# A change to a kernel

A Trainium2 kernel in raw Bass. Each change is traced through the code before it is run; then its result is given, and at the end why.

## The inputs

From the reference program:

~~~python
D_MODEL = 1024
BATCH = 1
SEQ = 256
DEPTH = 2
GRID_W = 64
CTX_LEN = 256
N_MIXERS = 2
NORM_EPS = 1e-6
N_MOD = 6
SSD_D_INNER = 2 * D_MODEL
SSD_HEAD_DIM = 64
SSD_N_HEADS = SSD_D_INNER // SSD_HEAD_DIM
SSD_N_GROUPS = 4
SSD_D_STATE = 128
SSD_CONV = 5
SSD_CHUNK = 128
SSD_CONV_DIM = SSD_D_INNER + 2 * SSD_N_GROUPS * SSD_D_STATE
SSD_IN_DIM = SSD_D_INNER + SSD_CONV_DIM + 2 * SSD_N_HEADS
ATT_HEAD_DIM = 64
ATT_Q_HEADS = D_MODEL // ATT_HEAD_DIM
ATT_KV_HEADS = 4
ATT_GROUP = ATT_Q_HEADS // ATT_KV_HEADS
ATT_Q_BLOCK = 128
ATT_SCALE = ATT_HEAD_DIM ** -0.5
ROPE_THETA = 10000.0
ATT_QKV_DIM = (ATT_Q_HEADS + 2 * ATT_KV_HEADS) * ATT_HEAD_DIM
MOE_GROUPS = 4
MOE_EXPERTS_PER_GROUP = 8
MOE_EXPERTS = MOE_GROUPS * MOE_EXPERTS_PER_GROUP
MOE_TOP_K = 2
MOE_D_FF = D_MODEL // 2
MOE_ROW_BLOCK = 256
N_SSD_LAYERS = (DEPTH + 1) // 2
N_ATT_LAYERS = DEPTH // 2
kernel_name = "hybrid_ssd_gqa_hmoe_dit"
~~~

The reference program's inputs, by name, type and shape:

~~~text
x: float32 [1, 256, 1024]
c: float32 [1, 1024]
ctx: float32 [1, 256, 1024]
c_ctx: float32 [1024]
mod_w: float32 [2, 1024, 6144]
mod_b: float32 [2, 6144]
norm1_g: float32 [2, 1024]
norm2_g: float32 [2, 1024]
ssd_w_in: float32 [1, 1024, 5184]
ssd_conv_w: float32 [1, 5, 3072]
ssd_conv_b: float32 [1, 3072]
ssd_dt_bias: float32 [1, 2, 32]
ssd_a_log: float32 [1, 2, 32]
ssd_d: float32 [1, 32]
ssd_norm_g: float32 [1, 2048]
ssd_w_out: float32 [1, 2048, 1024]
att_w_qkv: float32 [1, 1024, 1536]
att_q_gain: float32 [1, 64]
att_k_gain: float32 [1, 64]
att_w_o: float32 [1, 1024, 1024]
moe_w_group: float32 [2, 1024, 4]
moe_b_group: float32 [2, 4]
moe_w_router: float32 [2, 1024, 32]
moe_b_router: float32 [2, 32]
moe_w_gate: float32 [2, 32, 1024, 512]
moe_w_up: float32 [2, 32, 1024, 512]
moe_w_down: float32 [2, 32, 512, 1024]
~~~

## The kernel

This version passes the check below. Parts that the changes do not touch are left out, as marked.

~~~python
from contextlib import ExitStack
import numpy as np
import concourse.bass as bass
from concourse import mybir
ALU = mybir.AluOpType
ACT = mybir.ActivationFunctionType
AX = mybir.AxisListType.X
F32 = mybir.dt.float32
I32 = mybir.dt.int32
U32 = mybir.dt.uint32
P = 128
D = 1024
KD = D // P
SEQ = 256
NT = 2 * SEQ // P
# ... lines 16 to 19 left out
COLS = 512
MODU = NMOD * D // COLS
MODC = 4 * COLS
MODG = NMOD * D // MODC
DI = 2048
HEADS, HD, GROUPS, NS = 32, 64, 4, 128
HG = HEADS // GROUPS
TAPS = 5
XBC = DI + 2 * GROUPS * NS
NCH = XBC // P
GW = DI // GROUPS
QH, KVH = 16, 4
E, EG, EPG, F = 32, 4, 8, 512
BR = 64
C_ID, C_LE, C_GT, C_GE, C_LT, C_ONE, C_IOTA = (i * P for i in range(7))
# ... lines 35 to 41 left out
C_N = C_PICK + 8
SKIP = 8192
def overflow_blocks(tokens):
    return (2 * tokens - 1) // BR
def consts_array():
# ... lines 47 to 50 left out
    for half, w, r in np.ndindex(2, 2, 2):
        pick[32 * (2 * w + half) + r, half, w, r] = 1
    e = np.broadcast_to(np.arange(E)[None], (P, E))
    half, row = np.divmod(np.arange(P)[:, None], BR)
    to = 2 * (np.arange(E)[None] * BR + row) + half - SKIP
    return np.concatenate([*parts, tok, e, e * BR, np.zeros((P, P)), row, to, pick.reshape(P, 8)], 1).astype(np.float32)
def rope_array():
    half = HD // 2
# ... lines 59 to 64 left out
def hybrid_block(nc, a, out):
    ctx = ExitStack()
    with ctx:
        def sem(name):
            return ctx.enter_context(nc.semaphore(name))
        def sb(name, shape, dt=F32):
            return ctx.enter_context(nc.sbuf_tensor(name, shape, dt))
        def dram(name, shape):
            return nc.dram_tensor(name, shape, F32, kind="Internal").ap()
        RING3 = 3 * SLOT
        mem = sb("mem", [P, RING3 + 38912])
        def region(at, size, pattern=None, parts=P, **dims):
            v = mem[0:parts, at:at + size]
            return v.rearrange(pattern, **dims) if pattern else v
        A0 = RING3
        A_XROW, A_AT, A_BCT, A_Y, A_H, A_WORK = A0, A0 + 8192, A0 + 12288, A0 + 18432, A0 + 26624, A0 + 30720
        ring_at = [0, SLOT, 2 * SLOT, A0, A0 + SLOT, A0 + 2 * SLOT]
        consts = sb("consts", [P, C_N])
        smalls = sb("smalls", [P, 512])
        sm_at = [0]
        def small(size, pattern=None, **dims):
            v = smalls[:, sm_at[0]:sm_at[0] + size]
            sm_at[0] += size
            assert sm_at[0] <= 512
            return v.rearrange(pattern, **dims) if pattern else v
        ident = consts[:, C_ID:C_ID + P]
# ... lines 91 to 96 stand in the diff
        for u in range(XBC // COLS):
            mine, other = (0, 2) if u % 2 == 0 else (2, 0)
# ... lines 99 to 101 left out
        U_EARLY = {unit: n for n, unit in enumerate(early)}
        U_Z = len(early)
        U_WOUT = U_Z + 4
# ... lines 105 to 111 left out
        order6 = [order3[(first6 - U_Z + j) % 3] for j in range(3)] + [3, 4, 5]
        def slot_of(n):
            if n < U_Z:
                return early_slots[n]
            return order3[(n - U_Z) % 3] if n < first6 else order6[(n - first6) % 6]
# ... lines 117 to 126 left out
        z_mm = sem("z_mm")
# ... lines 128 to 155 left out
        def unit(n, pattern="p (k n) -> p k n", **dims):
            dims = dims or {"k": KD}
            at = ring_at[slot_of(n)]
            return mem[:, at:at + SLOT].rearrange(pattern, **dims)
        def unit_wait(eng, n):
            eng.wait_ge(ring_in[slot_of(n)], 16 * use_of[n])
# ... lines 162 to 200 left out
        mhalf = small(4)
# ... lines 202 to 207 left out
        def bc(v, axis, n):
            v = v.unsqueeze(axis)
            return v.to_broadcast([n if i == axis else m for i, m in enumerate(v.shape)])
        def link(dve, ins):
            chain[0] += 1
            ins.then_inc(dve_chain, 1)
            dve.wait_ge(dve_chain, chain[0])
        mrow = region(A_Y, 1024, "p (b n) -> p b n", b=2)
        mbias = region(A_Y + 1024, 1024, "p (b n) -> p b n", b=2)
        NG = 2 * MODG
        mod_zero = sem("mod_zero")
        mod_ev = sem("mod_ev")
# ... lines 220 to 273 left out
        xin = region(A_H, NT * D, "p (t d) -> p t d", t=NT)
        xn = [region(at, 4096, "p (t d) -> p t d", t=NT) for at in (A_Y + 4096, A_WORK)]
        aT = [region(at, 4096, "p (k n) -> p k n", k=KD) for at in (A_AT, A_BCT + 6144)]
# ... lines 277 to 353 left out
        def norm1_pe(pe, l):
            if l:
                pe.wait_ge(moe_out, 1)
            for i in range(8):
                s, kp = divmod(i, 4)
# ... lines 359 to 364 left out
                for kk in range(2):
                    for t in range(2):
                        c = kk * SEQ + t * P
                        tp = nc.tensor.transpose(psum[N1B[i % 6]][:, c:c + P], xn[l][:, 2 * s + t, 2 * kp + kk::KD],
                                                 ident)
                tp.then_inc(n1_tp, 1)
        def mod_cols_pe(pe):
            pe.wait_ge(mod_ev, 1)
            for k in range(KD):
                for half in range(2):
                    mm = nc.tensor.matmul(psum[6][64 * half:64 * half + 64, 4 * k:4 * k + 4], lhsT=mrow[:, 0, k::KD],
# ... lines 376 to 382 stand in the diff
        PADW = SEQ + TAPS - 1
        cin = region(A_WORK, 4 * PADW, "p (b s n) -> p b s n", b=2, s=2)
        cacc = region(A_WORK + 1040, 1024, "p (b n) -> p b n", b=2)
        cxT = region(A_WORK + 2064, 1024, "p (b n) -> p b n", b=2)
        convw = region(A_WORK + 3088, NCH * TAPS, "p (c j) -> p c j", c=NCH)
        convb = region(A_WORK + 3208, NCH)
        wdt = region(A_Y + 3072, KD * 64, "p (k n) -> p k n", k=KD)
        sw_in = sem("sw_in")
        cv_pad = sem("cv_pad")
        cv_in = sem("cv_in")
        cv_out = sem("cv_out")
        cv_silu = sem("cv_silu")
        cv_tp = sem("cv_tp")
        cv_row = sem("cv_row")
        DECAYS_AT = 3
        NROW = 20
        def conv_pe(pe):
            def transposes(c):
                pe.wait_ge(cv_silu, c + 1)
                if c >= 2:
                    pe.wait_ge(cv_row, c - 1)
                for t in range(NT):
                    src = cxT[:, c % 2, t * P:(t + 1) * P] if c < 16 else BT[:, c - 16, t * P:(t + 1) * P]
                    tp = nc.tensor.transpose(psum[4 + c % 2][:, t * P:(t + 1) * P], src, ident)
# ... lines 407 to 410 left out
            for c in range(NCH):
                if c == DECAYS_AT:
                    decay_pe(pe)
                if c % 4 == 0:
                    unit_wait(pe, U_EARLY["xbc", c // 4])
                w = unit(U_EARLY["xbc", c // 4])
                if c >= 2:
                    pe.wait_ge(cv_in, c - 1)
                for k in range(KD):
                    mm = nc.tensor.matmul(psum[c % 2][:, :], lhsT=w[:, k, (c % 4) * P:(c % 4 + 1) * P],
                                          rhs=aT[0][:, k, :], start=(k == 0), stop=(k == KD - 1))
                mm.then_inc(cv_mm, 1)
                if 2 <= c < NROW + 2:
                    transposes(c - 2)
                mod_pe(pe, mod_after(c))
        def conv_act(act):
            act.wait_ge(cv_pad, 2)
# ... lines 428 to 433 stand in the diff
                        act.wait_ge(cv_out, c - 1)
                    nc.scalar.activation(cin[:, c % 2, :, 2:2 + SEQ], psum[c % 2][:, :].rearrange(
                        "p (s n) -> p s n", s=2), ACT.Copy).then_inc(cv_in, 1)
                if 1 <= c < NCH + 1:
                    d = c - 1
                    act.wait_ge(cv_out, d + 1)
                    if 2 <= d < 16:
                        act.wait_ge(cv_tp, d - 1)
                    to = cxT[:, d % 2, :] if d < 16 else BT[:, d - 16, :] if d < 20 else CT[:, d - 20, :]
                    nc.scalar.activation(to, cacc[:, d % 2, :], ACT.Silu, bias=convb[:, d:d + 1]).then_inc(cv_silu, 1)
# ... lines 444 to 450 stand in the diff
            for b in range(2):
                nc.vector.memset(cin[:, b, :, :], 0.0).then_inc(cv_pad, 1)
            dve.wait_ge(sw_in, 16 * 5)
            for c in range(NCH):
                if c == DECAYS_AT:
                    decay_dve(dve)
                dve.wait_ge(cv_in, c + 1)
                if c >= 2:
                    dve.wait_ge(cv_silu, c - 1)
# ... lines 460 to 465 left out
                        link(dve, st)
                st.then_inc(cv_out, 1)
# ... lines 468 to 474 stand in the diff
        dtb = region(A_WORK + 5632, 64)
        alog = region(A_WORK + 5696, 64)
        nega = region(A_WORK + 5760, 64)
        dt_mm = sem("dt_mm")
        dt_x = sem("dt_x")
        dt_u = sem("dt_u")
        dt_w = sem("dt_w")
        dt_l = sem("dt_l")
# ... lines 483 to 488 stand in the diff
            for t in range(NT):
                for k in range(KD):
                    mm = nc.tensor.matmul(psum[7][:, t * 64:(t + 1) * 64], lhsT=aT[0][:, k, t * P:(t + 1) * P],
                                          rhs=wdt[:, k, :], start=(k == 0), stop=(k == KD - 1))
            mm.then_inc(dt_mm, 1)
        def dt_dve(dve):
            x, r, w, m, u, lg = tmp6
            dve.wait_ge(dt_mm, 1)
            link(dve, nc.vector.tensor_tensor(x.rearrange("p (t n) -> p t n", t=NT),
                                              psum[7][:, 0:256].rearrange("p (t n) -> p t n", t=NT),
                                              bc(dtb, 1, NT), ALU.add))
# ... lines 500 to 510 left out
            link(dve, nc.vector.tensor_tensor(w, w, u, ALU.mult))
# ... lines 512 to 521 stand in the diff
            x, r, w, m, u, lg = tmp6
            act.wait_ge(sw_in, 16 * 5)
            nc.scalar.activation(nega, alog, ACT.Exp).then_inc(dt_u, 1)
            act.wait_ge(dt_x, 1)
            nc.scalar.activation(u, w, ACT.Exp, scale=-1.0).then_inc(dt_u, 1)
            act.wait_ge(dt_w, 1)
            nc.scalar.activation(lg, w, ACT.Ln).then_inc(dt_l, 1)
        def decay_act(act):
            for d in range(2):
                act.wait_ge(ex_mm, d + 1)
                nc.scalar.activation(EX[:, d].rearrange("p t w h -> p (t w h)"), psum[7][:, 0:384],
                                     ACT.Exp).then_inc(ex_ev, 1)
        def decay_pe(pe):
# ... lines 535 to 563 stand in the diff
        sc_y = sem("sc_y")
# ... lines 565 to 700 stand in the diff
        gn_ms = sem("gn_ms")
        gn_rs = sem("gn_rs")
        gn_y = sem("gn_y")
# ... lines 704 to 828 stand in the diff
        mA = region(M0 + 2048, 2048, "p (s d) -> p s d", s=2)
# ... lines 830 to 835 left out
        NR = EG + E
# ... lines 837 to 910 left out
        def norm2_pool(pool, l):
# ... lines 912 to 918 stand in the diff
            mod_wait(pool, NG if l else MODG)
            for s in range(ns):
                pool.dma_start(mA[:, s, :], mod_dram[l, s:s + 1, 4 * D:5 * D].to_broadcast([P, D])).then_inc(n2_in, 16)
                pool.dma_start(mB[:, s, :], mod_dram[l, s:s + 1, 3 * D:4 * D].to_broadcast([P, D])).then_inc(n2_in, 16)
            pool.dma_start(gain2, a["norm2_g"][l:l + 1, :].to_broadcast([P, D])).then_inc(n2_in, 16)
            pool.dma_start(wrt[:, :, 0:EG], a["moe_w_group"][l].rearrange("(p k) n -> p k n", k=KD)).then_inc(n2_in, 16)
            pool.dma_start(wrt[:, :, EG:], a["moe_w_router"][l].rearrange("(p k) n -> p k n", k=KD)).then_inc(n2_in, 16)
            pool.dma_start(brt[:, 0:EG], a["moe_b_group"][l:l + 1, :].to_broadcast([P, EG])).then_inc(n2_in, 16)
            pool.dma_start(brt[:, EG:], a["moe_b_router"][l:l + 1, :].to_broadcast([P, E])).then_inc(n2_in, 16)
            pool.wait_ge(n2_ms, l + 1)
            nc.gpsimd.tensor_tensor(rstd[:, :], ms[:, :], mhalf[:, :], ALU.pow).then_inc(n2_rstd, 1)
            for s in range(ns):
                pool.dma_start(gate2[:, s, :], mod_dram[l, s:s + 1, 5 * D:6 * D].to_broadcast([P, D])).then_inc(n2_g2, 16)
        N2_IN = [16 * 9, 16 * 16]
        def norm2_act(act, l):
            nt, t0 = tiles[l], base_t[l]
            for t in range(nt):
                mixer_done(act, l, t)
                if t == 0 and l == 0:
                    act.wait_ge(gn_tp, 16)
# ... lines 939 to 952 left out
        def norm2_pe(pe, l):
# ... lines 954 to 958 left out
            def logits(t):
# ... lines 960 to 962 left out
                for k in range(KD):
                    mm = nc.tensor.matmul(psum[6][:, t * NR:(t + 1) * NR], lhsT=fT[:, t % 2, k, :], rhs=wrt[:, k, :],
                                          start=(k == 0), stop=(k == KD - 1))
                mm.then_inc(rt_lg, 1)
            for t in range(nt):
                pe.wait_ge(n2_f, t0 + t + 1)
                for half in range(2):
                    if t >= 1:
                        pe.wait_ge((n2_ea, n2_ed)[half], t0 + t)
                    for k in range(4):
                        tp = nc.tensor.transpose(psum[4 + half][:, k * P:(k + 1) * P], frow[:, t % 2, 4 * half + k::KD],
# ... lines 974 to 1113 left out
        HF = F // 2
# ... lines 1115 to 1503 left out
            def turn(i):
                pe.wait_ge(at_p, i + 1)
                if i >= 2:
                    pe.wait_ge(at_pe, i - 1)
                for k in range(NT):
                    tp = nc.tensor.transpose(psum[2 + i % 2][:, k * P:(k + 1) * P], prob[:, i % 2, k * P:(k + 1) * P], ident)
                tp.then_inc(at_pt, 1)
# ... lines 1511 to 1573 left out
        def attn_dve(dve):
# ... lines 1575 to 1614 left out
            def evac(i):
                dve.wait_ge(at_pt, i + 1)
                if i >= 2:
                    dve.wait_ge(at_pv, i - 1)
                V.tensor_copy(probT[:, i % 2].rearrange("p k n -> p (k n)"), psum[2 + i % 2][:, :]).then_inc(at_pe, 1)
# ... lines 1620 to 1637 left out
            for i in range(2 * NTL):
                u, t = divmod(i, NTL)
                cs = slice(u * COLS, (u + 1) * COLS)
# ... lines 1641 to 1666 left out
        def _(sp):
# ... lines 1668 to 1670 left out
            for n in range(U_MOE[0]):
                load_unit(sp, n)
                if n == U_Z + 2:
# ... lines 1674 to 1680 left out
            for t in range(NTL):
                sp.wait_ge(cb_x, NT + t + 1)
                sp.dma_start(out[0, t * P:(t + 1) * P, :], xin[:, t, :]).then_inc(out_st, 16)
            sp.wait_ge(out_st, 16 * NTL)
        @block.gpsimd
        def _(pool):
            pool.dma_start(xin[:, 0:2, :], a["x"][0].rearrange("(t p) d -> p t d", p=P)).then_inc(x_in, 16)
            pool.dma_start(xin[:, 2:4, :], a["ctx"][0].rearrange("(t p) d -> p t d", p=P)).then_inc(x_in, 16)
            pool.dma_start(wdt, a["ssd_w_in"][0, :, DI + XBC:].rearrange("(p k) n -> p k n", k=KD)).then_inc(sw_in, 16)
            pool.dma_start(convw, a["conv_w"]).then_inc(sw_in, 16)
# ... lines 1691 to 1696 stand in the diff
            norm1_pool(pool, 0)
# ... lines 1698 to 1704 stand in the diff
            norm1_rstd_pool(pool, 1)
            attn_pool(pool)
# ... lines 1707 to 1709 left out
        def _(act):
            act.wait_ge(s_c, 32)
            for r in range(2):
                nc.scalar.activation(silu_c[:, :, r], craw[:, r, :], ACT.Silu).then_inc(s_silu_c, 1)
            norm1_square_act(act, 0)
            norm1_act(act, 0)
# ... lines 1716 to 1722 stand in the diff
            norm1_act(act, 1)
            attn_act(act)
# ... lines 1725 to 1727 left out
        def _(pe):
# ... lines 1729 to 1732 left out
            scan_pe(pe)
# ... lines 1734 to 1760 left out
~~~

## The check

Each version is built for the chip and then run in the instruction-level simulator with its race detector on. The run must end, and the outputs must be finite and agree with the reference within bounds. A version can fail by a data race, a semaphore race, a deadlock, NaN or inf, wrong values, a read of memory that it has not written, or a refusal by the build. The simulator fills memory that was never written with NaN and refuses most reads of bytes that still belong to an earlier tile.

## Change 1, to the kernel above

~~~diff
--- before.py
+++ after.py
@@ -91,6 +91,7 @@
         psum = [ctx.enter_context(nc.psum_tensor(f"bank{i}", [P, COLS], F32)) for i in range(8)]
         mod_dram = dram("mod_dram", [2, 2, NMOD * D])
         f_dram = dram("f_dram", [NT * P, D])
+        ac_dram = dram("ac_dram", [2, NT, GROUPS, HG * P])
         MOD_FIRST = 4
         early = [("mod", q) for q in range(MOD_FIRST)]
         early_slots = [1, 2, 0, 1]
@@ -376,7 +377,7 @@
                                           rhs=consts[:, C_PICK + 4 * half:C_PICK + 4 * half + 4], start=True, stop=True,
                                           skip_group_check=True)
             mm.then_inc(n1_mc, 1)
-        xrow = region(A_XROW, 8192, "p (t c) -> p t c", t=NT)
+        xrow = region(A_XROW, 8192, "p (g t c) -> p g t c", g=GROUPS, t=NT)
         BT = region(A_BCT, 2048, "p (g n) -> p g n", g=GROUPS)
         CT = region(A_BCT + 2048, 2048, "p (g n) -> p g n", g=GROUPS)
         Brow = region(A_BCT + 4096, 2048, "p (t g n) -> p t g n", t=NT, g=GROUPS)
@@ -428,6 +429,11 @@
             for c in range(NCH + 3):
                 if c == DECAYS_AT:
                     decay_act(act)
+                if c == DECAYS_AT + 1:
+                    for d in range(2):
+                        act.wait_ge(ex_ac, d + 1)
+                        act.dma_start(ac_dram[d].rearrange("t g (r n) -> (t g r) n", r=HG), acT[:, d, :]).then_inc(
+                            ac_st, 16)
                 if c < NCH:
                     act.wait_ge(cv_mm, c + 1)
                     if c >= 2:
@@ -444,7 +450,7 @@
                 if 3 <= c < NROW + 3:
                     d = c - 3
                     act.wait_ge(cv_tp, d + 1)
-                    to = xrow[:, :, d * P:(d + 1) * P] if d < 16 else Brow[:, :, d - 16, :]
+                    to = xrow[:, d // 4, :, d % 4 * P:(d % 4 + 1) * P] if d < 16 else Brow[:, :, d - 16, :]
                     nc.scalar.activation(to, psum[4 + d % 2][:, :].rearrange("p (t n) -> p t n", t=NT),
                                          ACT.Copy).then_inc(cv_row, 1)
         def conv_dve(dve):
@@ -468,7 +474,9 @@
                 mod_dve(dve, mod_after(c))
         dtT = A_WORK + 6144
         dt = region(dtT, 256, "p (t d h) -> p t d h", t=NT, d=2)
-        dtA = region(dtT + 256, 256, "p (t d h) -> p t d h", t=NT, d=2)
+        dtA = region(dtT + 256, 256, "p (d t h) -> p d t h", t=NT, d=2)
+        acol = region(A_Y + 7168, 256, "p (d t h) -> p d t h", t=NT, d=2)
+        acT = region(A_Y + 7424, 256, "p (d n) -> p d n", d=2)
         EX = region(dtT + 512, 768, "p (d t w h) -> p d t w h", d=2, t=NT, w=3)
         wend = region(dtT + 1280, 256, "p (d t h) -> p d t h", d=2, t=NT)
         tmp6 = [region(A_WORK + 4096 + 256 * i, 256) for i in range(6)]
@@ -483,6 +491,8 @@
         dt_A = sem("dt_A")
         ex_mm = sem("ex_mm")
         ex_ev = sem("ex_ev")
+        ex_ac = sem("ex_ac")
+        ac_st = sem("ac_st")
         wend_ok = sem("wend_ok")
         def dt_pe(pe):
             pe.wait_ge(sw_in, 16 * 5)
@@ -512,10 +522,14 @@
             dtf = dt.rearrange("p t d h -> p (t d h)")
             link(dve, nc.vector.tensor_tensor(dtf, w, r, ALU.add))
             link(dve, nc.vector.tensor_scalar(nega, nega, -1.0, None, ALU.mult))
-            nc.vector.tensor_tensor(dtA.rearrange("p t d h -> p t (d h)"), dt.rearrange("p t d h -> p t (d h)"),
-                                    bc(nega, 1, NT), ALU.mult).then_inc(dt_A, 1)
+            nc.vector.tensor_tensor(dtA.rearrange("p d t h -> p t d h"), dt,
+                                    bc(nega.rearrange("p (d h) -> p d h", d=2), 1, NT), ALU.mult).then_inc(dt_A, 1)
         def decay_dve(dve):
-            dve.wait_ge(ex_ev, 2)
+            for d in range(2):
+                dve.wait_ge(ex_ev, d + 1)
+                rows = psum[7][:, 0:384].rearrange("p (t w h) -> p t w h", t=NT, w=3)
+                nc.vector.tensor_copy(acol[:, d], rows[:, :, 0, :])
+                nc.vector.tensor_copy(acT[:, d, :], psum[7][:, 384:512]).then_inc(ex_ac, 1)
             for d in range(2):
                 nc.vector.tensor_tensor(wend[:, d], EX[:, d, :, 1, :], dt[:, :, d, :], ALU.mult).then_inc(wend_ok, 1)
         def dt_act(act):
@@ -535,29 +549,47 @@
             pe.wait_ge(dt_A, 1)
             for d in range(2):
                 if d:
-                    pe.wait_ge(ex_ev, 1)
+                    pe.wait_ge(ex_ac, 1)
                 upto, after = ((C_LE, C_GT), (C_GE, C_LT))[d]
                 for t in range(NT):
                     for w, c in enumerate((upto, after, C_ONE)):
                         at = (t * 3 + w) * HEADS
                         mm = nc.tensor.matmul(psum[7][:, at:at + HEADS], lhsT=consts[:, c:c + P],
-                                              rhs=dtA[:, t, d, :], start=True, stop=True)
+                                              rhs=dtA[:, d, t, :], start=True, stop=True)
+                mm = nc.tensor.matmul(psum[7][:, 384:512], lhsT=dtA[:, d].rearrange("p t h -> p (t h)"),
+                                      rhs=consts[:, upto:upto + P], start=True, stop=True)
                 mm.then_inc(ex_mm, 1)
-        y = region(A_Y, 8192, "p (t c) -> p t c", t=NT)
-        h = region(A_H, 4096, "p (d g n) -> p d g n", d=2, g=GROUPS)
-        RU = region(A_WORK, 2048, "p (b r n) -> p b r n", b=2, r=HG)
-        EB = region(A_WORK + 2048, 2048, "p (b r n) -> p b r n", b=2, r=HG)
+        y = region(A_WORK, 4096, "p (b t n) -> p b t n", b=2, t=NT)
         xdt = region(A_WORK + 4096, 1024, "p (b r n) -> p b r n", b=2, r=HG)
         xw = region(A_WORK + 5120, 1024, "p (b r n) -> p b r n", b=2, r=HG)
-        cbm = sb("cbm", [P, P])
         ytmp = region(A_WORK + 7680, COLS)
+        zs = region(A_Y, 1024, "p (b n) -> p b n", b=2)
+        xd = region(A_Y + 1024, 1024, "p (b r n) -> p b r n", b=2, r=HG)
+        acB = region(A_Y + 2048, 2048, "p (b r n) -> p b r n", b=2, r=HG)
+        EB = region(A_Y + 4096, 2048, "p (b r n) -> p b r n", b=2, r=HG)
+        h = region(A_Y + 6144, 1024, "p (d n) -> p d n", d=2)
+        cbm = region(A_Y + 7680, 512, "p (t d n) -> p t d n", t=2, d=2)
+        yT = region(A_XROW, 8192, "p (c n) -> p c n", c=16)
+        otmp = region(A_WORK + 4096, 1024, "p (b n) -> p b n", b=2)
+        gate1 = region(A_BCT, 2048, "p (s d) -> p s d", s=2)
+        dskip = small(HEADS)
+        ngain = small(16)
+        gss = small(16, "p (g t) -> p g t", g=GROUPS)
+        gms = small(16, "p (g t) -> p g t", g=GROUPS)
+        grs = small(16, "p (g t) -> p g t", g=GROUPS)
         STEPS = [(0, 2), (1, 3), (0, 3), (1, 2), (0, 0), (1, 1), (0, 1), (1, 0)]
-        ITEMS = [(d, t, g, s) for s, (d, t) in enumerate(STEPS) for g in range(GROUPS)]
-        sc_ru = sem("sc_ru")
+        FIRST = (0, 1, 4, 5)
+        SK, NH = len(STEPS), len(STEPS) - 2
+        NI = GROUPS * SK
+        ZT = [3, 2, 1, 0]
+        GATED = {2: 0, 3: 1, 6: 2, 7: 3}
+        sc_in = sem("sc_in")
+        sc_ac = [sem(f"sc_ac{i}") for i in range(2)]
         sc_xdt = sem("sc_xdt")
         sc_xw = sem("sc_xw")
+        sc_xd = sem("sc_xd")
+        sc_cb = sem("sc_cb")
         sc_seg = sem("sc_seg")
-        sc_cb = sem("sc_cb")
         sc_e = sem("sc_e")
         sc_cbm = sem("sc_cbm")
         sc_mix = sem("sc_mix")
@@ -565,136 +597,7 @@
         sc_st = sem("sc_st")
         sc_yev = sem("sc_yev")
         sc_h = sem("sc_h")
-        NI = len(ITEMS)
-        NST = NI - 2 * GROUPS
-        def heads(v, g):
-            return v[:, g * HG:(g + 1) * HG]
-        def scan_pool(pool):
-            pool.wait_ge(cv_row, NROW)
-            pool.wait_ge(cv_silu, NCH)
-            pool.wait_ge(wend_ok, 2)
-            for i, (d, t, g, s) in enumerate(ITEMS):
-                b = i % 2
-                x_g = xrow[:, t, g * GW:(g + 1) * GW].rearrange("p (r n) -> p r n", r=HG)
-                if i >= 2:
-                    pool.wait_ge(sc_seg, i - 1)
-                tri = (C_LE, C_GE)[d]
-                nc.gpsimd.tensor_tensor(RU[:, b], bc(heads(dtA[:, t, d], g), 2, P), bc(consts[:, tri:tri + P], 1, HG),
-                                        ALU.mult).then_inc(sc_ru, 1)
-                if i >= 2:
-                    pool.wait_ge(sc_y, i - 1)
-                nc.gpsimd.tensor_tensor(xdt[:, b], x_g, bc(heads(dt[:, t, d], g), 2, HD), ALU.mult).then_inc(sc_xdt, 1)
-                if i < NST:
-                    if i >= 2:
-                        pool.wait_ge(sc_st, i - 1)
-                    nc.gpsimd.tensor_tensor(xw[:, b], x_g, bc(heads(wend[:, d, t], g), 2, HD), ALU.mult).then_inc(
-                        sc_xw, 1)
-        def scan_pe(pe):
-            def head(i):
-                d, t, g, s = ITEMS[i]
-                b = i % 2
-                pe.wait_ge(sc_ru, i + 1)
-                if i >= 2:
-                    pe.wait_ge(sc_e, 2 * (i - 1))
-                c = (C_GT, C_LT)[d]
-                for q in range(2):
-                    mm = nc.tensor.matmul(psum[2 * b + q][:, :], lhsT=consts[:, c:c + P],
-                                          rhs=RU[:, b, 4 * q:4 * q + 4, :].rearrange("p r n -> p (r n)"),
-                                          start=True, stop=True)
-                mm.then_inc(sc_seg, 1)
-                if i >= 1:
-                    pe.wait_ge(sc_cbm, i)
-                nc.tensor.matmul(psum[4][:, 0:P], lhsT=BT[:, g, t * P:(t + 1) * P], rhs=CT[:, g, t * P:(t + 1) * P],
-                                 start=True, stop=True).then_inc(sc_cb, 1)
-            pe.wait_ge(cv_silu, NCH)
-            pe.wait_ge(cv_row, NROW)
-            pe.wait_ge(ex_ev, 2)
-            pe.wait_ge(mod_ev, NG)
-            pe.wait_ge(cv_in, NCH)
-            head(0)
-            for i, (d, t, g, s) in enumerate(ITEMS):
-                if i + 1 < NI:
-                    head(i + 1)
-                b = i % 2
-                pe.wait_ge(sc_mix, i + 1)
-                pe.wait_ge(sc_xdt, i + 1)
-                if i >= 1:
-                    pe.wait_ge(sc_yev, i)
-                if s >= 2:
-                    pe.wait_ge(sc_h, i - 8 + 1)
-                    nc.tensor.matmul(psum[6][:, :], lhsT=CT[:, g, t * P:(t + 1) * P], rhs=h[:, d, g, :],
-                                     start=True, stop=True)
-                for r in range(HG):
-                    mm = nc.tensor.matmul(psum[5][:, r * HD:(r + 1) * HD], lhsT=EB[:, b, r, :], rhs=xdt[:, b, r, :],
-                                          start=True, stop=True)
-                mm.then_inc(sc_y, 1)
-                if i < NST:
-                    pe.wait_ge(sc_xw, i + 1)
-                    if i >= 1:
-                        pe.wait_ge(sc_h, i)
-                    nc.tensor.matmul(psum[7][:, :], lhsT=Brow[:, t, g, :],
-                                     rhs=xw[:, b].rearrange("p r n -> p (r n)"), start=True, stop=True).then_inc(
-                        sc_st, 1)
-        def scan_act(act):
-            for i in range(NI):
-                b = i % 2
-                act.wait_ge(sc_seg, i + 1)
-                if i >= 2:
-                    act.wait_ge(sc_y, i - 1)
-                for q in range(2):
-                    nc.scalar.activation(EB[:, b, 4 * q:4 * q + 4, :].rearrange("p r n -> p (r n)"),
-                                         psum[2 * b + q][:, :], ACT.Exp).then_inc(sc_e, 1)
-        def scan_dve(dve):
-            def tail(i):
-                d, t, g, s = ITEMS[i]
-                first = s in (0, 1, 4, 5)
-                y_g = y[:, t, g * GW:(g + 1) * GW]
-                dve.wait_ge(sc_y, i + 1)
-                if s < 2:
-                    nc.vector.tensor_copy(y_g, psum[5][:, :]).then_inc(sc_yev, 1)
-                else:
-                    link(dve, nc.vector.tensor_tensor(ytmp.rearrange("p (r n) -> p r n", r=HG),
-                                                      psum[6][:, :].rearrange("p (r n) -> p r n", r=HG),
-                                                      bc(heads(EX[:, d, t, 0], g), 2, HD), ALU.mult))
-                    nc.vector.tensor_tensor(y_g if first else ytmp, ytmp, psum[5][:, :],
-                                            ALU.add).then_inc(sc_yev, 1)
-                    dve.wait_ge(sc_yev, i + 1)
-                    if not first:
-                        link(dve, nc.vector.tensor_tensor(y_g, y_g, ytmp, ALU.add))
-                if i < NST:
-                    dve.wait_ge(sc_st, i + 1)
-                    if s < 2:
-                        nc.vector.tensor_copy(h[:, d, g, :], psum[7][:, :]).then_inc(sc_h, 1)
-                    else:
-                        hv = h[:, d, g, :].rearrange("p (r n) -> p r n", r=HG)
-                        link(dve, nc.vector.tensor_tensor(hv, hv, bc(heads(EX[:, d, t, 2], g), 2, HD), ALU.mult))
-                        nc.vector.tensor_tensor(h[:, d, g, :], h[:, d, g, :], psum[7][:, :], ALU.add).then_inc(sc_h, 1)
-            for i, (d, t, g, s) in enumerate(ITEMS):
-                b = i % 2
-                dve.wait_ge(sc_cb, i + 1)
-                if i >= 1:
-                    dve.wait_ge(sc_mix, i)
-                m = (C_LE, C_GE)[d]
-                nc.vector.tensor_tensor(cbm[:, :], psum[4][:, 0:P], consts[:, m:m + P], ALU.mult).then_inc(sc_cbm, 1)
-                dve.wait_ge(sc_cbm, i + 1)
-                dve.wait_ge(sc_e, 2 * i + 2)
-                nc.vector.tensor_tensor(EB[:, b], EB[:, b], bc(cbm[:, :], 1, HG), ALU.mult).then_inc(sc_mix, 1)
-                if i >= 1:
-                    tail(i - 1)
-            tail(NI - 1)
-        yT = region(A_XROW, 8192, "p (c n) -> p c n", c=16)
-        zs = region(A_WORK, 1024, "p (b n) -> p b n", b=2)
-        dskip = region(A_WORK + 1024, HEADS)
-        ngain = region(A_WORK + 1056, 16)
-        gss = region(A_WORK + 1072, 16, "p (g t) -> p g t", g=GROUPS)
-        gms = region(A_WORK + 1088, 16, "p (g t) -> p g t", g=GROUPS)
-        grs = region(A_WORK + 1104, 16, "p (g t) -> p g t", g=GROUPS)
-        gjunk = region(A_WORK + 4096, NT * COLS, "p (t n) -> p t n", t=NT)
-        otmp = region(A_WORK + 2048, 1024, "p (b n) -> p b n", b=2)
-        gate1 = region(A_BCT, 2048, "p (s d) -> p s d", s=2)
         fin_in = sem("fin_in")
-        fin_xd = sem("fin_xd")
-        fin_add = sem("fin_add")
         z_silu = sem("z_silu")
         z_mul = sem("z_mul")
         gn_ss = sem("gn_ss")
@@ -704,125 +607,280 @@
         gn_tp = sem("gn_tp")
         gn_T = sem("gn_T")
         m1_x = sem("m1_x")
-        def finish_pool(pool):
-            pool.wait_ge(sc_mix, NI)
-            pool.wait_ge(sc_xdt, NI)
-            pool.dma_start(dskip, a["ssd_d"].to_broadcast([P, HEADS])).then_inc(fin_in, 16)
-            pool.dma_start(ngain, a["norm_cols"]).then_inc(fin_in, 16)
-            pool.wait_ge(fin_in, 32)
-            for t in range(NT):
-                xv = xrow[:, t, :].rearrange("p (r n) -> p r n", r=HEADS)
-                nc.gpsimd.tensor_tensor(xv, xv, bc(dskip, 2, HD), ALU.mult).then_inc(fin_xd, 1)
-            pool.wait_ge(sc_y, NI)
-            pool.wait_ge(sc_h, NST)
-            for s, name in enumerate(("x", "ctx")):
-                pool.dma_start(xin[:, 2 * s:2 * s + 2, :], a[name][0].rearrange("(t p) d -> p t d", p=P)).then_inc(
-                    fin_in, 16)
+        def heads(v, g):
+            return v[:, g * HG:(g + 1) * HG]
+        def firsts(i):
+            g, k = divmod(i, SK)
+            return 4 * g + sum(f < k for f in FIRST)
+        def scan_pool(pool):
+            pool.wait_ge(wend_ok, 2)
+            pool.wait_ge(sc_in, 32)
+            for i in range(NI):
+                g, k = divmod(i, SK)
+                d, t = STEPS[k]
+                b = i % 2
+                if k == 0:
+                    pool.wait_ge(cv_row, 4 * (g + 1))
+                x_g = xrow[:, g, t, :].rearrange("p (r n) -> p r n", r=HG)
+                if i >= 2:
+                    pool.wait_ge(sc_y, i - 1)
+                nc.gpsimd.tensor_tensor(xdt[:, b], x_g, bc(heads(dt[:, t, d], g), 2, HD), ALU.mult).then_inc(sc_xdt, 1)
+                if k < NH:
+                    n = NH * g + k
+                    if n >= 2:
+                        pool.wait_ge(sc_st, n - 1)
+                    nc.gpsimd.tensor_tensor(xw[:, n % 2], x_g, bc(heads(wend[:, d, t], g), 2, HD), ALU.mult).then_inc(
+                        sc_xw, 1)
+                if k in FIRST:
+                    if i >= 4:
+                        pool.wait_ge(sc_yev, i - 3)
+                    nc.gpsimd.tensor_tensor(xd[:, firsts(i) % 2], x_g, bc(heads(dskip, g), 2, HD), ALU.mult).then_inc(
+                        sc_xd, 1)
+                if k == 1 and g:
+                    grs_pool(pool, g - 1)
+            pool.wait_ge(sc_cb, 4 * GROUPS)
+            for s in range(2):
                 pool.dma_start(gate1[:, s, :], mod_dram[0, s:s + 1, 2 * D:3 * D].to_broadcast([P, D])).then_inc(
                     fin_in, 16)
-            for g in range(GROUPS):
-                pool.wait_ge(gn_ms, g + 1)
-                nc.gpsimd.tensor_tensor(grs[:, g, :], gms[:, g, :], mhalf[:, :], ALU.pow).then_inc(gn_rs, 1)
+            grs_pool(pool, GROUPS - 1)
+        def grs_pool(pool, g):
+            pool.wait_ge(gn_ms, g + 1)
+            nc.gpsimd.tensor_tensor(grs[:, g, :], gms[:, g, :], mhalf[:, :], ALU.pow).then_inc(gn_rs, 1)
+        def scan_pe(pe):
+            def gate(n, part):
+                g = n // NT
+                if part == 0:
+                    if n % NT == 0:
+                        unit_wait(pe, U_Z + g)
+                    if n >= 2:
+                        pe.wait_ge(z_silu, n - 1)
+                w = unit(U_Z + g)
+                t = ZT[n % NT]
+                for k in range(4 * part, 4 * part + 4):
+                    mm = nc.tensor.matmul(psum[n % 2][:, :], lhsT=aT[0][:, k, t * P:(t + 1) * P], rhs=w[:, k, :],
+                                          start=(k == 0), stop=(k == KD - 1))
+                if part:
+                    mm.then_inc(z_mm, 1)
+            def cb(i):
+                g, k = divmod(i, SK)
+                t = STEPS[k][1]
+                if k == 0:
+                    pe.wait_ge(cv_silu, 20 + g + 1)
+                n = firsts(i)
+                if n:
+                    pe.wait_ge(sc_cbm, n)
+                nc.tensor.matmul(psum[4][:, 0:P], lhsT=BT[:, g, t * P:(t + 1) * P], rhs=CT[:, g, t * P:(t + 1) * P],
+                                 start=True, stop=True).then_inc(sc_cb, 1)
+            pe.wait_ge(cv_in, NCH)
+            pe.wait_ge(ex_ev, 2)
+            for i in range(NI):
+                g, k = divmod(i, SK)
+                d, t = STEPS[k]
+                b = i % 2
+                if i == 0:
+                    cb(0)
+                gate(i // 2, k % 2)
+                if (i + 1) % SK in FIRST and i + 1 < NI:
+                    cb(i + 1)
+                if i >= 1:
+                    pe.wait_ge(sc_yev, i)
+                if k >= 2:
+                    pe.wait_ge(sc_h, NH * g + k - 1)
+                    nc.tensor.matmul(psum[6][:, :], lhsT=CT[:, g, t * P:(t + 1) * P], rhs=h[:, d, :],
+                                     start=True, stop=True)
+                pe.wait_ge(sc_mix, i + 1)
+                pe.wait_ge(sc_xdt, i + 1)
+                for r in range(HG):
+                    mm = nc.tensor.matmul(psum[5][:, r * HD:(r + 1) * HD], lhsT=EB[:, b, r, :], rhs=xdt[:, b, r, :],
+                                          start=True, stop=True)
+                mm.then_inc(sc_y, 1)
+                if k < NH:
+                    n = NH * g + k
+                    if k == 0:
+                        pe.wait_ge(cv_row, 16 + g + 1)
+                    pe.wait_ge(sc_xw, n + 1)
+                    if n >= 1:
+                        pe.wait_ge(sc_h, n)
+                    nc.tensor.matmul(psum[7][:, :], lhsT=Brow[:, t, g, :],
+                                     rhs=xw[:, n % 2].rearrange("p r n -> p (r n)"), start=True, stop=True).then_inc(
+                        sc_st, 1)
+                if g and k >= 4:
+                    turn(pe, g - 1, k - 4)
+        def turn(pe, g, q):
+            i = 4 * g + q
+            if q == 0:
+                pe.wait_ge(gn_y, NT * (g + 1))
+            if i >= 2:
+                pe.wait_ge(gn_T, i - 1)
+            for t in range(NT):
+                tp = nc.tensor.transpose(psum[2 + i % 2][:, t * P:(t + 1) * P], y[:, g % 2, t, q * P:(q + 1) * P], ident)
+            tp.then_inc(gn_tp, 1)
+        WB = [0, 1, 4, 5, 6, 7, 2, 3]
         def finish_pe(pe):
-            def gate(g):
-                unit_wait(pe, U_Z + g)
-                w = unit(U_Z + g)
-                for t in range(NT):
-                    i = NT * g + t
-                    if i >= 2:
-                        pe.wait_ge(z_silu, i - 1)
-                    for k in range(KD):
-                        mm = nc.tensor.matmul(psum[i % 2][:, :], lhsT=aT[0][:, k, t * P:(t + 1) * P], rhs=w[:, k, :],
-                                              start=(k == 0), stop=(k == KD - 1))
-                    mm.then_inc(z_mm, 1)
-            def turn(g):
-                pe.wait_ge(gn_y, NT * (g + 1))
-                for q in range(4):
-                    i = 4 * g + q
-                    if i >= 2:
-                        pe.wait_ge(gn_T, i - 1)
-                    for t in range(NT):
-                        tp = nc.tensor.transpose(psum[2 + i % 2][:, t * P:(t + 1) * P],
-                                                 y[:, t, g * GW + q * P:g * GW + (q + 1) * P], ident)
-                    tp.then_inc(gn_tp, 1)
-            pe.wait_ge(sc_e, 2 * NI)
-            gate(0)
-            for g in range(GROUPS):
-                if g + 1 < GROUPS:
-                    gate(g + 1)
-                turn(g)
-            pe.wait_ge(gn_T, 16)
-            pe.wait_ge(z_silu, 16)
-            pe.wait_ge(sc_yev, NI)
-            pe.wait_ge(sc_h, NST)
+            pe.wait_ge(z_silu, NT * GROUPS)
+            pe.wait_ge(sc_cbm, 4 * GROUPS)
+            pe.wait_ge(gn_T, 12)
             for n in range(4):
                 half, part = divmod(n, 2)
+                if n == 1:
+                    for q in range(4):
+                        turn(pe, GROUPS - 1, q)
+                    pe.wait_ge(gn_T, 16)
                 unit_wait(pe, U_WOUT + n)
                 w = unit(U_WOUT + n)
                 for t in range(NT):
+                    if n == 0 and t == 3:
+                        pe.wait_ge(sc_yev, NI)
+                    if n == 2 and t == 0:
+                        pe.wait_ge(sc_h, NH * GROUPS)
                     for c in range(8):
-                        mm = nc.tensor.matmul(psum[4 - 4 * half + t][:, :], lhsT=yT[:, 8 * part + c, t * P:(t + 1) * P],
+                        mm = nc.tensor.matmul(psum[WB[4 * half + t]][:, :], lhsT=yT[:, 8 * part + c, t * P:(t + 1) * P],
                                               rhs=w[:, c, :], start=(part == 0 and c == 0), stop=(part == 1 and c == 7))
                     mm.then_inc(wout_mm, 1)
-        def finish_act(act):
-            def square(g):
-                act.wait_ge(z_mul, NT * (g + 1))
-                if g:
-                    act.wait_ge(gn_ss, NT * g)
-                for t in range(NT):
-                    nc.scalar.activation(gjunk[:, t], y[:, t, g * GW:(g + 1) * GW], ACT.Square,
-                                         accum_out=gss[:, g, t:t + 1]).then_inc(gn_ss, 1)
-            def evac(g):
-                for i in range(4 * g, 4 * g + 4):
-                    act.wait_ge(gn_tp, i + 1)
-                    nc.scalar.activation(yT[:, i, :], psum[2 + i % 2][:, :], ACT.Identity,
-                                         scale=ngain[:, i:i + 1]).then_inc(gn_T, 1)
-            act.wait_ge(fin_in, 32)
-            act.wait_ge(sc_mix, NI)
-            act.wait_ge(sc_seg, NI)
-            for g in range(GROUPS):
-                for t in range(NT):
-                    i = NT * g + t
-                    act.wait_ge(z_mm, i + 1)
+        def scan_act(act):
+            def load(i):
+                g, k = divmod(i, SK)
+                d, t = STEPS[k]
+                act.dma_start(acB[:, i % 2].rearrange("p r n -> p (r n)"),
+                              ac_dram[d, t, g:g + 1, :].to_broadcast([P, HG * P])).then_inc(sc_ac[i % 2], 16)
+            def silu(n):
+                act.wait_ge(z_mm, n + 1)
+                if n >= 2:
+                    act.wait_ge(z_mul, n - 1)
+                    act.wait_ge(gn_ss, n - 1)
+                nc.scalar.activation(zs[:, n % 2, :], psum[n % 2][:, :], ACT.Silu).then_inc(z_silu, 1)
+            def square(n):
+                g, t = n // NT, ZT[n % NT]
+                act.wait_ge(z_mul, n + 1)
+                nc.scalar.activation(zs[:, n % 2, :], y[:, g % 2, t, :], ACT.Square,
+                                     accum_out=gss[:, g, t:t + 1]).then_inc(gn_ss, 1)
+            def evac(i):
+                g = i // 4
+                act.wait_ge(sc_xdt, SK * (g + 1))
+                act.wait_ge(sc_xw, NH * (g + 1))
+                act.wait_ge(sc_xd, 4 * (g + 1))
+                act.wait_ge(gn_tp, i + 1)
+                nc.scalar.activation(yT[:, i, :], psum[2 + i % 2][:, :], ACT.Identity,
+                                     scale=ngain[:, i:i + 1]).then_inc(gn_T, 1)
+            act.wait_ge(ac_st, 32)
+            act.wait_ge(cv_tp, 16)
+            act.wait_ge(sc_in, 32)
+            act.wait_ge(dt_mm, 1)
+            for i in range(2):
+                load(i)
+            for i in range(NI + 3):
+                g, k = divmod(i, SK)
+                if i < NI:
+                    d, t = STEPS[k]
+                    b = i % 2
+                    act.wait_ge(sc_ac[b], 16 * (i // 2 + 1))
                     if i >= 2:
-                        act.wait_ge(z_mul, i - 1)
-                    nc.scalar.activation(zs[:, i % 2, :], psum[i % 2][:, :], ACT.Silu).then_inc(z_silu, 1)
-                if g == 0:
-                    act.wait_ge(fin_add, NT)
-                square(g)
-                if g >= 1:
-                    evac(g - 1)
-            evac(GROUPS - 1)
-        def finish_dve(dve):
-            for t in range(NT):
-                dve.wait_ge(fin_xd, t + 1)
-                nc.vector.tensor_tensor(y[:, t, :], y[:, t, :], xrow[:, t, :], ALU.add).then_inc(fin_add, 1)
-            dve.wait_ge(fin_add, NT)
-            def mul(g):
-                for t in range(NT):
-                    i = NT * g + t
-                    dve.wait_ge(z_silu, i + 1)
-                    y_g = y[:, t, g * GW:(g + 1) * GW]
-                    nc.vector.tensor_tensor(y_g, y_g, zs[:, i % 2, :], ALU.mult).then_inc(z_mul, 1)
-            def norm(g):
+                        act.wait_ge(sc_y, i - 1)
+                    for r in range(HG):
+                        hd = g * HG + r
+                        seg = nc.scalar.activation(EB[:, b, r, :], acB[:, b, r, :], ACT.Relu, scale=-1.0,
+                                                   bias=acol[:, d, t, hd:hd + 1])
+                    seg.then_inc(sc_seg, 1)
+                    act.wait_ge(sc_seg, i + 1)
+                    if i + 2 < NI:
+                        load(i + 2)
+                    nc.scalar.activation(EB[:, b].rearrange("p r n -> p (r n)"), EB[:, b].rearrange("p r n -> p (r n)"),
+                                         ACT.Exp, scale=-1.0).then_inc(sc_e, 1)
+                if i >= 2 and i % 2 == 0 and i // 2 - 1 < NT * GROUPS:
+                    silu(i // 2 - 1)
+                for kk, j in GATED.items():
+                    if i >= kk + 3 and (i - kk - 3) % SK == 0:
+                        square(4 * ((i - kk - 3) // SK) + j)
+                if g and k in (6, 7):
+                    evac(4 * (g - 1) + k - 6)
+                if g >= 2 and k in (0, 1):
+                    evac(4 * (g - 2) + k + 2)
+            for i in range(12, 16):
+                evac(i)
+        def scan_dve(dve):
+            def masks(i):
+                k = i % SK
+                n = firsts(i)
+                tb = STEPS[k][1] % 2
+                dve.wait_ge(sc_cb, n + 1)
+                if i >= 2:
+                    dve.wait_ge(sc_mix, i)
+                for d, m in enumerate((C_LE, C_GE)):
+                    op = nc.vector.tensor_tensor(cbm[:, tb, d, :], psum[4][:, 0:P], consts[:, m:m + P], ALU.mult)
+                op.then_inc(sc_cbm, 1)
+                dve.wait_ge(sc_cbm, n + 1)
+            def mix(i):
+                d, t = STEPS[i % SK]
+                b = i % 2
+                if i % SK in FIRST:
+                    masks(i)
+                dve.wait_ge(sc_e, i + 1)
+                nc.vector.tensor_tensor(EB[:, b], EB[:, b], bc(cbm[:, t % 2, d, :], 1, HG), ALU.mult).then_inc(
+                    sc_mix, 1)
+            def tail(i):
+                g, k = divmod(i, SK)
+                d, t = STEPS[k]
+                y_g = y[:, g % 2, t, :]
+                n = firsts(i)
+                if k in FIRST and g >= 2:
+                    dve.wait_ge(gn_tp, 4 * (g - 1))
+                dve.wait_ge(sc_y, i + 1)
+                if k < 2:
+                    dve.wait_ge(sc_xd, n + 1)
+                    nc.vector.tensor_tensor(y_g, psum[5][:, :], xd[:, n % 2].rearrange("p r n -> p (r n)"),
+                                            ALU.add).then_inc(sc_yev, 1)
+                else:
+                    link(dve, nc.vector.tensor_tensor(ytmp.rearrange("p (r n) -> p r n", r=HG),
+                                                      psum[6][:, :].rearrange("p (r n) -> p r n", r=HG),
+                                                      bc(heads(EX[:, d, t, 0], g), 2, HD), ALU.mult))
+                    if k in FIRST:
+                        link(dve, nc.vector.tensor_tensor(ytmp, ytmp, psum[5][:, :], ALU.add))
+                        dve.wait_ge(sc_xd, n + 1)
+                        nc.vector.tensor_tensor(y_g, ytmp, xd[:, n % 2].rearrange("p r n -> p (r n)"),
+                                                ALU.add).then_inc(sc_yev, 1)
+                    else:
+                        nc.vector.tensor_tensor(ytmp, ytmp, psum[5][:, :], ALU.add).then_inc(sc_yev, 1)
+                        dve.wait_ge(sc_yev, i + 1)
+                        link(dve, nc.vector.tensor_tensor(y_g, y_g, ytmp, ALU.add))
+                if k < NH:
+                    dve.wait_ge(sc_st, NH * g + k + 1)
+                    if k < 2:
+                        nc.vector.tensor_copy(h[:, d, :], psum[7][:, :]).then_inc(sc_h, 1)
+                    else:
+                        hv = h[:, d, :].rearrange("p (r n) -> p r n", r=HG)
+                        link(dve, nc.vector.tensor_tensor(hv, hv, bc(heads(EX[:, d, t, 2], g), 2, HD), ALU.mult))
+                        nc.vector.tensor_tensor(h[:, d, :], h[:, d, :], psum[7][:, :], ALU.add).then_inc(sc_h, 1)
+                if k in GATED:
+                    n = 4 * g + GATED[k]
+                    dve.wait_ge(z_silu, n + 1)
+                    nc.vector.tensor_tensor(y_g, y_g, zs[:, n % 2, :], ALU.mult).then_inc(z_mul, 1)
+            def mean(g):
                 dve.wait_ge(gn_ss, NT * (g + 1))
                 nc.vector.tensor_scalar(gms[:, g, :], gss[:, g, :], 1.0 / GW, EPS, ALU.mult, ALU.add).then_inc(gn_ms, 1)
+            def norm(g):
                 dve.wait_ge(gn_rs, g + 1)
                 for t in range(NT):
-                    y_g = y[:, t, g * GW:(g + 1) * GW]
+                    y_g = y[:, g % 2, t, :]
                     nc.vector.tensor_scalar(y_g, y_g, grs[:, g, t:t + 1], None, ALU.mult).then_inc(gn_y, 1)
-            mul(0)
-            for g in range(GROUPS):
-                norm(g)
-                if g + 1 < GROUPS:
-                    mul(g + 1)
-            dve.wait_ge(fin_in, 16 * 6)
+            mix(0)
+            for i in range(NI):
+                g, k = divmod(i, SK)
+                if i + 1 < NI:
+                    mix(i + 1)
+                tail(i)
+                if g and k == 1:
+                    mean(g - 1)
+                if g and k == 2:
+                    norm(g - 1)
+            mean(GROUPS - 1)
+            norm(GROUPS - 1)
+        def finish_dve(dve):
+            dve.wait_ge(fin_in, 32)
             for i in range(2 * NT):
                 half, t = divmod(i, NT)
                 cs = slice(half * COLS, (half + 1) * COLS)
                 dve.wait_ge(wout_mm, 2 * NT * half + NT + t + 1)
-                link(dve, nc.vector.tensor_tensor(otmp[:, i % 2, :], psum[4 - 4 * half + t][:, :], gate1[:, t // 2, cs],
-                                                  ALU.mult))
+                link(dve, nc.vector.tensor_tensor(otmp[:, i % 2, :], psum[WB[i]][:, :], gate1[:, t // 2, cs], ALU.mult))
                 nc.vector.tensor_tensor(xin[:, t, cs], xin[:, t, cs], otmp[:, i % 2, :], ALU.add).then_inc(m1_x, 1)
         M0 = A_BCT
         gate2 = region(M0, 2048, "p (s d) -> p s d", s=2)
@@ -912,7 +970,7 @@
             ns = (2, 1)[l]
             if l == 0:
                 pool.wait_ge(sc_y, NI)
-                pool.wait_ge(sc_st, NST)
+                pool.wait_ge(sc_st, NH * GROUPS)
                 pool.wait_ge(gn_tp, 16)
             else:
                 pool.wait_ge(at_otp, 4)
@@ -1691,6 +1749,8 @@
             pool.dma_start(convb, a["conv_b"]).then_inc(sw_in, 16)
             for v, name in ((dtb, "ssd_dt_bias"), (alog, "ssd_a_log")):
                 pool.dma_start(v, a[name].rearrange("a d h -> a (d h)").to_broadcast([P, 64])).then_inc(sw_in, 16)
+            pool.dma_start(dskip, a["ssd_d"].to_broadcast([P, HEADS])).then_inc(sc_in, 16)
+            pool.dma_start(ngain, a["norm_cols"]).then_inc(sc_in, 16)
             pool.wait_ge(mod_zero, 1)
             for g in range(2):
                 mod_bias_pool(pool, g)
@@ -1698,7 +1758,6 @@
             norm1_rstd_pool(pool, 0)
             mod_pool(pool)
             scan_pool(pool)
-            finish_pool(pool)
             norm2_pool(pool, 0)
             moe_pool(pool, 0)
             norm1_pool(pool, 1)
@@ -1716,7 +1775,6 @@
             dt_act(act)
             conv_act(act)
             scan_act(act)
-            finish_act(act)
             norm2_act(act, 0)
             moe_act(act, 0)
             norm1_square_act(act, 1)
~~~

### Trace

1. Hunks in order.
- New DRAM tensor `ac_dram` [2,4,4,1024].
- `xrow` relaid as (g t c).
- `conv_act` at c=4 stores `acT` to `ac_dram` (waits `ex_ac`, increments `ac_st`).
- The `xrow` write index follows the new layout.
- `dtA` relaid as (d t h); new `acol` (A_Y+7168) and `acT` (A_Y+7424).
- New semaphores `ex_ac`, `ac_st`.
- `decay_dve` copies bank 7 into `acol` and `acT`.
- `decay_pe` waits on `ex_ac` and adds a matmul into `psum[7][:, 384:512]`. New regions: `y` at A_WORK; `zs`, `xd`, `acB`, `EB`, `h`, `cbm` in A_Y; `otmp`; the smalls.
- The scan and finish stages are merged, group-major; bank table `WB`; the reload of `xin` goes.
- `NST` becomes `NH * GROUPS`; `dskip` and `ngain` load on `sc_in`; the calls to `finish_pool` and `finish_act` go.

2. Decay stage, bank 7. For d=0, PE writes columns 0:512 and increments `ex_mm`. ACT reads 0:384 and increments `ex_ev`. DVE waits `ex_ev >= d+1`, copies twice and increments `ex_ac` on the second copy. PE's d=1 waits `ex_ac >= 1`. ACT and DVE reads of the bank never overlap. The `acol` copy carries no increment, but it precedes the `acT` copy in the DVE queue, which the Trainium skill ("PSUM — Partial Sum Buffer") calls strict FIFO. `scan_act` reaches `acol` through `ac_st >= 32`, which follows `ex_ac >= 2`. `wend` reads `EX` after `ex_ev >= 2` from the d=1 trip.

3. Can the decay stage deadlock? PE at c=3 needs `ex_ac >= 1`. ACT's `decay_act` at c=3 needs `cv_tp >= 0` level work only: its c=2 trip needs `cv_mm >= 3` and `cv_out >= 2`, both produced before PE and DVE reach c=3. DVE's c=2 needs `cv_in >= 3` and `cv_silu >= 1`, both from ACT before c=3. No cycle forms.

4. Shapes of the store. `acT[:, d, :]` is [128,128], partition (t h). `ac_dram[d]` viewed as "(t g r) n" is 128 rows of 128. Head h = g·8+r, so the orders agree. The `load` broadcasts 1024 floats into `acB[:, b]`.

5. First scan write of bank 7. `scan_pe` waits `ex_ev >= 2`, not `ex_ac >= 2`. The state matmul at n=0 waits `sc_xw >= 1`; Pool waits `wend_ok >= 2`, incremented on DVE after the bank-7 copies. That chain closes it.

6. Does `y` overwrite live conv buffers? `y[:, 0]` covers A_WORK..+2048, over `cin` (0..1040) and `cacc` (1040..2064). DVE's first `tail` follows `conv_dve` in DVE order and waits `sc_y >= 1`. That needs `sc_mix`, then `sc_e` from `scan_act`, which follows all of `conv_act` on ACT. `y[:, 1]` over `cxT` and `convb` is first written at i=8, with `cv_tp >= 16` waited by ACT earlier.

7. Bank 4 at `cb(0)`. `conv_pe` transposes chunk d into `psum[4 + d % 2]`; d=18 uses bank 4 and d=19 bank 5. ACT copies chunk d at its trip c=d+3, so d=18 at c=21 and d=19 at c=22. The old `scan_pe` waited `cv_row >= NROW`; that wait is removed. The new opening waits are `cv_in >= 24`, `ex_ev >= 2`, `cv_silu >= 21`. `cv_in` reaches 24 at ACT's trip c=23, after the copies at c=21 and c=22 on the same in-order engine. Both banks are free by then.

8. Removed wait `pe.wait_ge(mod_ev, NG)`. `mrow` (A_Y..+1024) and `mbias` (A_Y+1024..+2048) now share bytes with `zs` and `xd`. Pool writes `xd` after `mod_pool` in program order, after `wend_ok`, `cv_row >= 4` and `sc_in`. Whether DVE's reads of `mbias` and the DMA out of `mrow` are finished at that point depends on the mod code, which is left out (lines 220 to 273).

9. `xd` reuse. Writes fall at i=0,1,4,5,8,... into slots 0,1,0,1. At i=4 Pool waits `sc_yev >= 1`; `tail(0)` reads slot 0 in the instruction that increments `sc_yev`. At i=5: `sc_yev >= 2`. At i=8 the slot-0 reader is `tail(4)`, count 5 = i−3. Exact on each trip.

10. `h`. Group 1, k=0, n=6: DVE's copy into `h[:,0]` waits `sc_st >= 7`. PE's last reader of `h[:,0]` is the i=6 matmul into bank 6, earlier in matmul order. For k=2 PE waits `sc_h >= NH*g+1`, the write at k=0 for d=0; k=7 waits count 6, the write at k=5, d=1. STEPS[7] is (1,0): correct.

11. `cbm`. `masks(4)` (t=0) writes tb 0. Slot 0 was read by `mix(0)` and `mix(3)` (t=2); it waits `sc_mix >= 4`. `masks(1)` writes the unread slot 1. `masks(0)`, `cb(n)` and `sc_cbm >= n` order bank 4.

12. Gating. `gate(n)` uses ZT = 3,2,1,0. GATED steps are k=2 (t=3), k=3 (t=2), k=6 (t=1), k=7 (t=0); indices agree. `silu(0)` runs at ACT i=2, `silu(1)` at i=4, after the Exp of item 4. DVE order is `mix(4)`, then `tail(3)`, which needs `z_silu >= 2`; ACT's i=4 needs `sc_y >= 3` only. `silu(2)` at i=6 waits `gn_ss >= 1`: `square(0)` at i=5. `silu(3)` at i=8 waits `gn_ss >= 2`: `square(1)` at i=6. `silu(4)` at i=10 waits `z_mul >= 3` and `gn_ss >= 3`: `square(2)` at i=9. `silu(5)` at i=12 has `square(3)` at i=10. `square(2)` writes `zs[0]` after `z_mul >= 3`, before `silu(4)`. PE's `gate(3)` at i=6 needs `z_silu >= 2`, available.

13. Norm cycle. `mean(0)` follows `tail(9)` and needs `gn_ss >= 4` (ACT i=10, needing `sc_y >= 9`). DVE's `mix(10)` precedes it and needs only the Exp of i=10. Pool's `grs_pool(0)` sits at the end of i=9, so `xdt(10)` follows `gn_ms >= 1`; `tail(9)` needs PE item 9 only. It resolves.

14. `evac`. `turn(0,q)` runs at PE i=12..15; `turn(0,2)` at the end of i=14 needs `gn_T >= 1`, from ACT i=14 (needs `sc_y >= 13`, `gn_tp >= 1`). `evac(2)` at ACT i=16 needs `gn_tp >= 3`. ACT's i=16 needs `sc_y >= 15`. For g=4 the loop gives `evac(10)`, `evac(11)` at i=32, 33, then 12..15. `yT` chunks 4g..4g+3 overlay `xrow[:, g]`, guarded by three Pool counts.

15. Relu form. Relu(acol − acB) then exp(−·) gives exp(acB − acol) where acB ≤ acol, the masked-in side, and 1 elsewhere, which the mask zeroes. `EB` Exp waits `sc_seg`; `load(i+2)` follows that wait too.

16. Finish. WB[3]=5 waits `sc_yev >= NI`; bank 6 was read before that increment. Bank 7 waits `sc_h`. Banks 2 and 3 follow `gn_T >= 16`. `otmp` over `xdt`: DVE after `wout_mm`. `otmp` slot reuse: written at i, read by the add at i−2, which precedes a linked instruction at i−1. `xin` stays intact since `h` left A_H. `gate1` covers `BT`, whose last readers are `cb` (`sc_cb >= 16`) and the transposes (`cv_row >= 16` only on Pool, but `sc_cb` follows them on PE).

17. `norm2_pool` loses the waits of `finish_pool`; its targets start at M0 = A_BCT, with `mA` over `CT`, guarded by `sc_y >= NI` and `sc_st >= 24`. The remaining layouts are left out. The smalls grow by 96; the total cannot be formed.

18. Forecast. No printed line shows a certain fault. The riskiest accesses are `cb(0)` into bank 4, closed by `pe.wait_ge(cv_in, NCH)`, and the `xd`/`zs` writes over `mbias`/`mrow`, whose deciding lines are left out. A pass is forecast, with a data race the most likely alternative.

Verdict before the run: it passes the check (chance of passing: 52 in 100).

### Result

The version passed the check.

## Why change 1 passed

A near version failed with a data race:

~~~text
PsumBankConflict: PSUM bank conflict (core 0): Activation READ(bank7) and the earlier DVE READ(bank7) both use PSUM bank 7, partitions 0-31, and nothing orders them: the earlier instruction is DVE instruction #52 and engine Activation is only synchronized with DVE instructions through #45.
Prior Instruction I-145 : DVE TensorCopy out=[dt.float32@mem_set+38144:[[51200, 128], [1, 128]]] in=[dt.float32@bank7_set+384:[[512, 128], [1, 128]]]  update:S[ex_ac]++1
Current Instruction I-3094 : ACT Activation wait:S[ex_mm]>=1 out=[dt.float32@mem_set+49664:[[51200, 128], [1, 384]]] in=[dt.float32@bank7_set:[[512, 128], [1, 384]], 0, 1, 0] func=ActivationFunctionType.Exp  update:S[ex_ev]++1
~~~

From that version to this one (the hunks that bear on the fault; 4 others are left out):

~~~diff
--- before.py
+++ after.py
@@ -527,9 +527,8 @@
         def decay_dve(dve):
             for d in range(2):
-                dve.wait_ge(ex_mm, d + 1)
+                dve.wait_ge(ex_ev, d + 1)
                 rows = psum[7][:, 0:384].rearrange("p (t w h) -> p t w h", t=NT, w=3)
-                nc.vector.tensor_scalar(negac[:, d], rows[:, :, 0, :], -1.0, None, ALU.mult)
+                nc.vector.tensor_copy(acol[:, d], rows[:, :, 0, :])
                 nc.vector.tensor_copy(acT[:, d, :], psum[7][:, 384:512]).then_inc(ex_ac, 1)
-            dve.wait_ge(ex_ev, 2)
             for d in range(2):
                 nc.vector.tensor_tensor(wend[:, d], EX[:, d, :, 1, :], dt[:, :, d, :], ALU.mult).then_inc(wend_ok, 1)
@@ -551,5 +550,4 @@
             for d in range(2):
                 if d:
-                    pe.wait_ge(ex_ev, 1)
                     pe.wait_ge(ex_ac, 1)
                 upto, after = ((C_LE, C_GT), (C_GE, C_LT))[d]
~~~

The change gives `psum[7]` a second reader in the decay stage. ScalarE's `decay_act` already read `psum[7][:, 0:384]`; VectorE's `decay_dve` now copies `rows[:, :, 0, :]` into `acol` and columns 384:512 into `acT`.

The Trainium skill ("PSUM — Partial Sum Buffer") states that two engines on one bank and quadrant at once collide, read against read included, even on disjoint columns. The message enforces the same rule.

In the near version `decay_dve` waited on `dve.wait_ge(ex_mm, d + 1)`, the same increment that releases `decay_act`. Both engines started from the matmul and nothing ordered them. The message names that pair: I-145, the copy at `bank7_set+384` that increments `ex_ac`, and I-3094, the Exp that waits `ex_mm>=1` and increments `ex_ev`.

This version waits on `dve.wait_ge(ex_ev, d + 1)`, so the copies follow the Exp. The bank is then used in one chain per trip: matmul, `ex_mm`, Exp, `ex_ev`, copies, `ex_ac`. That is why `pe.wait_ge(ex_ac, 1)` alone is enough before d=1 overwrites the bank, and the near version's `pe.wait_ge(ex_ev, 1)` could go. After d=1, the first state matmul into `psum[7]` waits on `sc_xw`, which Pool raises after `wend_ok >= 2`.

A chip run of either version is not run.

The trace in hindsight. Step 2 decided it: the wait on `ex_ev >= d+1` keeps the two readers of bank 7 apart. Step 18 ranked other accesses as riskiest.

Step 3, "needs `cv_tp >= 0` level work only": `decay_act` waits on `ex_mm >= d+1`, and for d=1 that needs `ex_ac >= 1` from VectorE.

Step 6, "first written at i=8": `y[:, 1]` starts at A_WORK+2048 and ends at +4096, and i=8 holds; the step stands. Step 12, "needs `sc_y >= 3` only", is also false as written: ACT's i=4 waits on `sc_ac[0]` too, and its `silu(1)` on `z_mm >= 2`, which PE raises at its item 3. Step 13, "`tail(9)` needs PE item 9 only", leaves out `dve.wait_ge(sc_xd, n + 1)`; Pool raises that count at i=9 before `grs_pool(0)`. The conclusions of steps 3, 12 and 13 stand.

Steps 8 and 17 rested on left-out lines. The pass settles them for the simulator: no race on `xd` and `zs` over `mbias` and `mrow`, and the smalls fit in 512.

To carry over. When a change adds a VectorE read of a PSUM bank and quadrant that ScalarE already reads, check that one of the two readers is ordered after the other, as here by a wait on the other's increment, rather than both only after the matmul, even where the columns are disjoint. Then check that the next matmul into the bank waits on the last reader of that chain.
